# A change to a kernel

A Trainium2 kernel in raw Bass. Each change is traced through the code before it is run; then its result is given, and at the end why.

## The inputs

From the reference program:

~~~python
D_MODEL = 1024
BATCH = 1
SEQ = 512
DEPTH = 1
RET_HEADS = 8
RET_DK = 64
RET_DV = 128
RET_CHUNK = 128
DIFF_HEADS = 8
DIFF_DK = 64
DIFF_DV = 2 * DIFF_DK
Q_BLOCK = 128
EPS = 1e-6
RET_QK = RET_HEADS * RET_DK
RET_V = RET_HEADS * RET_DV
DIFF_QK = DIFF_HEADS * 2 * DIFF_DK
DIFF_V = DIFF_HEADS * DIFF_DV
IN_SPLITS = (RET_QK, RET_QK, RET_V, RET_V, DIFF_QK, DIFF_QK, DIFF_V, DIFF_V, D_MODEL, D_MODEL)
N_IN = 2 * RET_QK + 2 * RET_V + 2 * DIFF_QK + 2 * DIFF_V + 2 * D_MODEL
D_MIX = D_MODEL
A_HEAD_DIM = 64
A_HEADS = (D_MIX // 2) // A_HEAD_DIM
A_WIDTH = A_HEADS * A_HEAD_DIM
DILATED_PATTERNS = ((128, 1), (512, 4), (2048, 16))
BLOCK = 128
B_HEADS = 8
QK_NOPE_DIM = 64
QK_ROPE_DIM = 32
V_HEAD_DIM = (D_MIX - A_WIDTH) // B_HEADS
B_WIDTH = B_HEADS * V_HEAD_DIM
Q_LORA_RANK = 256
KV_LORA_RANK = 128
ROPE_THETA = 10000.0
REL_BUCKETS = 32
REL_MAX_DISTANCE = 2048
IN_COLS = sum(IN_SPLITS_2)
_drawn_inputs = setup_inputs
def setup_inputs(seed=0):
    out = dict(first_inputs(seed))
    for name, value in second_inputs(seed + 1).items():
        if name != "x":
            out[name + "_2"] = value
    return out
def setup_inputs(seed=0):
    import zlib
    import numpy as np
    out = dict(_drawn_inputs(seed))
    spreads = {}
    factors = {'norm_g': 3.206,
     'ret_norm_g': 8.0,
     'diff_q_norm_g': 8.0,
     'diff_k_norm_g': 8.0,
     'diff_lq1': 200.0,
     'diff_lk1': 53.648,
     'diff_lq2': 8.0,
     'diff_lk2': 8.0,
     'diff_sub_norm_g': 8.0,
     'rel_bias_2': 8.0,
     'norm_gain_2': 6.105,
     'a_q_gain_2': 8.0,
     'a_k_gain_2': 8.0,
     'q_c_gain_2': 8.0,
     'kv_c_gain_2': 8.0,
     'qn_gain_2': 8.0,
     'qr_gain_2': 8.0,
     'kn_gain_2': 8.0,
     'kr_gain_2': 8.0}
    for name, (base, spread) in spreads.items():
        noise = np.random.default_rng([zlib.crc32(name.encode()), seed]).standard_normal(out[name].shape)
        drawn = base * np.exp(spread * noise) if base else spread * noise
        out[name] = __import__('jax').numpy.asarray(drawn.astype(out[name].dtype))
    for name, factor in factors.items():
        out[name] = (out[name] * factor).astype(out[name].dtype)
    return out
~~~

## The kernel

This version passes the check below. Parts that the changes do not touch are left out, as marked.

~~~python
from contextlib import ExitStack
import numpy as np
import concourse.bass as bass
from concourse import mybir
F32 = mybir.dt.float32
F32R = mybir.dt.float32r
I32 = mybir.dt.int32
ALU = mybir.AluOpType
ACT = mybir.ActivationFunctionType
AX = mybir.AxisListType
P = 128
S = 512
D = 1024
TT = S // P
KD = D // P
# ... lines 16 to 21 left out
QL, KVL, ROPE, NOPE = 256, 128, 32, 64
# ... lines 23 to 25 left out
RAW_SLOTS, CHUNK = 2, 2
SPLIT_SLOTS = 4
NCOL = 44
# ... lines 29 to 33 left out
def plan():
    g = []
    g += [("w_in", 512 * i, 512, KD, "copy", 512 * i) for i in range(4)]
    g += [("w_in", 7168 + 512 * i, 512, KD, "tanh", 512 * i) for i in range(2)]
    g += [("w_in", 2048 + 512 * i, 512, KD, "gate", 512 * i) for i in range(2)]
    g += [("ret_w_o", 512 * i, 512, KD, "mix", 512 * i) for i in range(2)]
    for i in range(2):
        g += [("w_in", 3072 + 1024 * j + 512 * i, 512, KD, "copy", 1024 * j + 512 * i) for j in range(3)]
        g += [("w_in", 6144 + 512 * i, 512, KD, "gate_d", 512 * i)]
    g += [("w_in", 8192 + 512 * i, 512, KD, "tanh", 512 * i) for i in range(2)]
# ... lines 44 to 53 left out
GROUPS = plan()
NG = len(GROUPS)
NK = [g[3] for g in GROUPS]
SLAB0 = [sum(NK[:i]) for i in range(NG)]
GROUP_OF = [g for g in range(NG) for _ in range(NK[g])]
CHUNKS = [(g, k, min(CHUNK, NK[g] - k)) for g in range(NG) for k in range(0, NK[g], CHUNK)]
CHUNK_OF = [c for c, (_, _, n) in enumerate(CHUNKS) for _ in range(n)]
CHUNK_START = [SLAB0[g] + k for g, k, _ in CHUNKS]
BY_ACT = [g[4] in ("copy", "copykv", "tanh") for g in GROUPS]
G_RET_OUT, G_DIFF_OUT, G_OUT, G_LAYER2, G_UQ, G_UKV, G_OUT2 = 8, 20, 22, 24, 27, 29, 34
# ... lines 64 to 72 stand in the diff
def diff_due(v):
    if v < DIFF_FIRST:
        return 0
# ... lines 76 to 92 left out
def in_steps(g):
    return in_diff(g) or in_heads(g)
# ... lines 95 to 107 left out
NORMED_INPUT = [g[0] in ("w_in", "w_in_2") for g in GROUPS]
def shape_constants():
    f = np.float32
    lg = np.log1p(-np.exp2(f(-5.0) - np.arange(RH, dtype=f))).astype(f)
    pos = np.arange(P, dtype=f)
    rel = pos[None, :] - pos[:, None]
    decay_t = np.where(rel[None] >= 0, np.exp(np.maximum(rel, 0)[None] * lg[:, None, None]), 0).astype(f)
    k_decay = np.exp((P - 1.0 - pos)[:, None] * lg[None]).astype(f)
    q_decay = np.exp((pos + 1.0)[:, None] * lg[None]).astype(f)
    chunk = np.exp(P * lg).astype(f)
# ... lines 118 to 124 left out
    bucket = np.where(dd < 16, dd, np.minimum(large, 31))
    count = sum(((dd % r == 0) & (dd // r <= w // r)).astype(int) for w, r in ((128, 1), (512, 4), (2048, 16)))
    valid = (d >= 0) & (count > 0)
    onehot = ((bucket[None] == np.arange(32)[:, None]) & valid[None]).astype(f)
    logc = np.where(valid, np.log(np.maximum(count, 1)), MASKED).astype(f)
    inv_freq = (10000.0 ** (-np.arange(0, ROPE, 2, dtype=np.float64) / ROPE)).astype(f)
    small = np.concatenate([k_decay, q_decay, chunk_cols, np.tile(inv_freq[None], (P, 1))], 1).astype(f)
    return {
        "c_ident": np.eye(P, dtype=f),
        "c_decay": np.ascontiguousarray(decay_t.transpose(1, 0, 2)).reshape(P, RH * P),
        "c_small": np.ascontiguousarray(small),
        "c_alibi": alibi, "c_causal": causal, "c_onehot": onehot,
        "c_logc": np.tile(logc[None], (H, 1)).astype(f),
    }
def build(nc, a):
    with ExitStack() as ctx:
        def sb(name, shape, dt, scope=ctx):
            return scope.enter_context(nc.sbuf_tensor(name, shape, dt))
        def sem(name):
            return ctx.enter_context(nc.semaphore(name))
# ... lines 145 to 149 left out
        x_sb = sb("x_sb", [P, TT, D], F32)
        hT_hi = sb("hT_hi", [P, KD, S], F32R)
        hT_lo = sb("hT_lo", [P, KD, S], F32R)
        raw = sb("raw", [P, RAW_SLOTS, CHUNK, 512], F32)
# ... lines 154 to 163 left out
            z_ret = sb("z_ret", [P, TT, 2048], F32, scope)
        sb("z_place", [P, TT, 3072], F32)
        with ExitStack() as scope:
# ... lines 167 to 172 stand in the diff
        with ExitStack() as scope:
            cT_hi = sb("cT_hi", [P, 3, S], F32R, scope)
            cT_lo = sb("cT_lo", [P, 3, S], F32R, scope)
# ... lines 176 to 182 left out
        tmp = sb("tmp", [P, 2, 512], F32)
        ident = sb("ident", [P, P], F32)
        cols_in = sb("cols_in", [P, NCOL], F32)
        cols = sb("cols", [P, NCOL], F32)
# ... lines 187 to 206 left out
        probs = sgd_sb[:, :, :].rearrange("p t d -> p (t d)").rearrange("p (n j s) -> p n j s", n=4, j=2)
        onehot = prob[0:32, 0, :, :].rearrange("p a b -> p (a b)")[:, 0:640]
        logc = prob[0:H, 1, :, :].rearrange("p a b -> p (a b)")[:, 0:640]
        bias_row = tmp[0:H, :, :].rearrange("p a b -> p (a b)")[:, 0:640]
        bias_dram = nc.dram_tensor("bias_dram", [H, 640], F32)
        Z = [ctx.enter_context(nc.psum_tensor(f"Z{i}", [P, 512], F32)) for i in range(4)]
        A = [ctx.enter_context(nc.psum_tensor(f"A{i}", [P, 512], F32)) for i in range(4)]
        kdec_c, qdec_c, chunk_c, freq_c = small[:, 0:8], small[:, 8:16], small[:, 16:20], small[:, 20:36]
        rms_ready, rms_mm, rms_in_row = sem("rms_ready"), sem("rms_mm"), sem("rms_in_row")
# ... lines 216 to 223 stand in the diff
        raw_ready = [sem("raw_ready0"), sem("raw_ready1")]
        hi_ready, lo_ready, slab_used, z_ready = sem("hi_ready"), sem("lo_ready"), sem("slab_used"), sem("z_ready")
        z_by_act, z_by_dve, th_ready, th_used = sem("z_by_act"), sem("z_by_dve"), sem("th_ready"), sem("th_used")
        t_ready, t_hi, t_lo = sem("t_ready"), sem("t_hi"), sem("t_lo")
        sq_ready, sq_used, src_ready = sem("sq_ready"), sem("sq_used"), sem("src_ready")
        acc_ready = sem("acc_ready")
        cols_ready, lam_dots, lam_exps, lam_ready = sem("cols_ready"), sem("lam_dots"), sem("lam_exps"), sem("lam_ready")
        row_mm, row_ready, o_normed = sem("row_mm"), sem("row_ready"), sem("o_normed")
        gated, head_normed = sem("gated"), sem("head_normed")
        r_t, r_turned, r_s, r_u, r_i, r_x = (sem(n) for n in ("r_t", "r_turned", "r_s", "r_u", "r_i", "r_x"))
        r_kf, r_pf, r_sf = sem("r_kf"), sem("r_pf"), sem("r_sf")
        r_xe, r_o, q_zeros, q_latent = sem("r_xe"), sem("r_o"), sem("q_zeros"), sem("q_latent")
        qk_t, qk_out, bias_r = sem("qk_t"), sem("qk_out"), sem("bias_r")
        s_mm, s_max, s_exp, s_comb = sem("s_mm"), sem("s_max"), sem("s_exp"), sem("s_comb")
        s_inv, s_scaled = sem("s_inv"), sem("s_scaled")
        gd_tanh, o_squared = sem("gd_tanh"), sem("o_squared")
        p_t, p_out, o_mm, o_out = sem("p_t"), sem("p_out"), sem("o_mm"), sem("o_out")
        trig_in, trig, latent = sem("trig_in"), sem("trig"), sem("latent")
        dve_chain, pool_chain = sem("dve_chain"), sem("pool_chain")
# ... lines 243 to 249 left out
        def slab_freed(eng, s):
            g = GROUP_OF[s]
            if s == SLAB0[g] + NK[g] - 1:
# ... lines 253 to 256 left out
        def tanh_of(g):
            return sgd_sb if g > G_DIFF else sg_sb
        def diff_qk_bank(w, i):
            return A[2] if w else A[2 + i]
        def diff_probs(j, n, w):
            return x_sb[:, n % 4, 512 * j:512 * j + w]
# ... lines 263 to 271 left out
        turn_dst = {"h": (hT_hi, hT_lo), "o": (oT_hi, oT_lo)}
        turn_src = {"x": x_sb, "o": o_sb, "m": m_sb}
        def turn_gain(g, k):
            c = TURNED[g][2]
            return cols[:, 41:42] if c == 41 else cols[:, c + k:c + k + 1]
# ... lines 277 to 298 left out
        def pair_split(p):
            return (cT_hi[:, p, :], cT_lo[:, p, :]) if p < 3 else (hT_hi[:, p, :], hT_lo[:, p, :])
        block = ctx.enter_context(nc.Block())
        @block.sync
        def _(sp):
            def chunk(c):
                g, k, n = CHUNKS[c]
                name, col, width = GROUPS[g][0:3]
                if c >= RAW_SLOTS:
# ... lines 308 to 332 stand in the diff
                    sp.dma_start(bias_dram[:, :], bias_row).then_inc(row_out, 16)
                    sp.wait_ge(row_out, 16)
                if g == G_DIFF_OUT + 1 and k == 0:
                    sp.wait_ge(p_t, 4 * H)
                    sp.wait_ge(s_comb, 4 * H)
                    for t in range(TT):
                        sp.dma_start(x_sb[:, t, :], a["x"][0, P * t:P * (t + 1), :]).then_inc(x_again, 16)
                if g == G_LAYER2 and k == 0:
                    sp.wait_ge(bias_r, H)
                    sp.dma_start(dist[:, :], a["c_causal"]).then_inc(causal_in, 16)
                for p, at in enumerate(((G_LAYER2 + 1, 0), (G_LAYER2 + 1, 0), (G_GATES, 4), (G_GATES + 1, 0))):
                    if (g, k) == at:
                        if p < 2:
                            sp.wait_ge(s_max, 8 * H)
                            sp.wait_ge(rms_ready, 2)
                        else:
                            sp.wait_ge(h_max, 8 * (p - 1))
                        for j in range(2):
# ... lines 351 to 353 left out
                            sp.dma_start(head_bias(slot), shifted).then_inc(dil_in[slot], 16)
                chunk(c)
            for i in range(2):
                for t in range(TT):
                    sp.wait_ge(z_by_dve, dve_evacs[NG - 2 + i] + t + 1)
                    sp.dma_start(a["out"][0, P * t:P * (t + 1), 512 * i:512 * i + 512],
                                 x_sb[:, t, 512 * i:512 * i + 512]).then_inc(out_done, 16)
            sp.wait_ge(out_done, 16 * 2 * TT)
        @block.scalar
        def _(act):
            count = {"t": 0, "th": 0, "acc": 0}
# ... lines 365 to 371 stand in the diff
                         raw[:, c % RAW_SLOTS, s - CHUNK_START[c], 0:width]).then_inc(hi_ready, 1)
            def take(g, t):
                _, _, width, _, kind, arg = GROUPS[g]
                if kind != "gateT":
                    act.wait_ge(z_ready, 4 * g + t + 1)
                if kind == "copy":
                    if g == G_RET_OUT + 2 and t == 0:
                        act.wait_ge(z_by_dve, dve_evacs[G_RET_OUT + 2])
                    if NORMED_INPUT[g]:
                        layer = int(g >= G_LAYER2)
                        act.wait_ge(rms_ready, layer + 1)
                        act.activation((z_ret if g < G_RET else z_sb)[:, t, arg:arg + width], Z[t][:, 0:width], ACT.Copy,
                                       scale=rms[:, layer, 0, t:t + 1]).then_inc(z_by_act, 1)
                    else:
                        act.copy(z_sb[:, t, arg:arg + width], Z[t][:, 0:width]).then_inc(z_by_act, 1)
                elif kind == "copykv":
                    act.copy(m_sb[:, t, arg:arg + width], Z[t][:, 0:width]).then_inc(z_by_act, 1)
                elif kind == "tanh":
                    act.activation(tanh_of(g)[:, t, arg:arg + width], Z[t][:, :], ACT.Tanh,
                                   scale=rms[:, 0, 1, t:t + 1]).then_inc(z_by_act, 1)
                elif kind == "gate_d":
                    if t >= 2:
                        act.wait_ge(z_by_dve, dve_evacs[g] + t - 1)
                    elif g == G_DIFF:
# ... lines 396 to 398 left out
                    act.activation(tmp[:, t % 2, :], Z[t][:, :], ACT.Tanh,
                                   scale=rms[:, 0, 1, t:t + 1]).then_inc(gd_tanh, 1)
                elif kind in ("gate", "gateT"):
                    if count["th"] >= 2:
                        act.wait_ge(th_used, count["th"] - 1)
                    if kind == "gateT":
                        act.wait_ge(z_by_dve, dve_evacs[g] + t + 1)
                        act.activation(tmp[:, t % 2, :], gateT[:, arg // P + t, :], ACT.Tanh,
                                       scale=0.5).then_inc(th_ready, 1)
                    else:
                        act.activation(tmp[:, t % 2, :], Z[t][:, :], ACT.Tanh,
                                       scale=rms[:, 0, 1, t:t + 1]).then_inc(th_ready, 1)
                    count["th"] += 1
            def turned(dst, gain):
# ... lines 413 to 423 stand in the diff
            def retention(stage):
                def turned_q(p):
                    act.wait_ge(r_t, turn_job("q", p) + 1)
                    for hh in range(2):
                        rows = slice(RDK * hh, RDK * (hh + 1))
                        last = act.copy(ret_queries(p)[rows, hh, :], A[2][rows, :])
                    last.then_inc(r_turned, 1)
                def turned_k(p):
                    act.wait_ge(r_t, turn_job("k", p) + 1)
                    act.activation(kT[:, p % 2, :], A[2][:, :], ACT.Copy, scale=RDK ** -0.5).then_inc(r_turned, 1)
# ... lines 434 to 452 left out
            def diff_queries(w):
                act.wait_ge(qk_t, 2 * w + 1)
                act.activation(qT[:, w % 2, :], diff_qk_bank(w, 0)[:, :], ACT.Copy,
                               scale=cols[:, 35:36]).then_inc(qk_out, 1)
            def diff_keys(w):
                act.wait_ge(qk_t, 2 * w + 2)
                act.activation(kT[:, w % 2, :], diff_qk_bank(w, 1)[:, :], ACT.Copy,
                               scale=cols[:, 36:37]).then_inc(qk_out, 1)
# ... lines 461 to 482 left out
            def heads_turned(p, c):
# ... lines 484 to 487 left out
                act.activation((kT if c % 2 else qT)[0:K, slot, :], bank[0:K, :], ACT.Copy, scale=gain).then_inc(h_qk, 1)
            def heads():
                N = 4 * H
                def pair_raw(p):
                    act.wait_ge(h_o, 4 * p + 4)
                    act.copy(o_raw(p), A[3][:, :]).then_inc(pair_out, 1)
# ... lines 494 to 499 left out
                def exps(n, j):
                    w = P * (n % 4 + 1)
                    act.wait_ge(h_max, 2 * n + j + 1)
                    act.activation(probs[:, n % 4, j, 0:w], probs[:, n % 4, j, 0:w], ACT.Exp, bias=nmax[:, j, n:n + 1],
                                   scale=-1.0, accum_out=rsum[:, n, j:j + 1]).then_inc(h_exp, 1)
# ... lines 505 to 522 left out
            def heads_slot(g, k, steps):
                v = TT * (KD * (g - G_VALUES) + k)
                hi(SLAB0[g] + k + 3)
# ... lines 526 to 528 left out
                for t in range(TT):
                    for _ in range(heads_due(v + t) - heads_due(v + t - 1)):
# ... lines 531 to 533 left out
            def diff_slot(g, k, steps):
                s, v = SLAB0[g] + k, TT * (KD * (g - G_DIFF0) + k)
                hi(s + 3)
# ... lines 537 to 539 left out
                if g + 1 in EARLY and k >= 4:
                    turned(turn_dst[TURNED[g + 1][1]][0][:, k - 4, :], turn_gain(g + 1, k - 4))
                for t in range(TT):
                    for _ in range(diff_due(v + t) - diff_due(v + t - 1)):
# ... lines 544 to 557 stand in the diff
                        take(g - 1, t)
                    if n > 2:
                        hi(SLAB0[g] + 2)
# ... lines 561 to 573 left out
                if g:
                    if g - 1 == G_LAT:
                        act.wait_ge(z_by_act, act_evacs[g])
                        for t in range(TT):
                            for i, (c0, c1) in enumerate(((0, 256), (256, 384), (384, 416))):
                                act.activation(tmp[:, 0, 0:c1 - c0], z_sb[:, t, Z_CQ + c0:Z_CQ + c1], ACT.Square,
# ... lines 580 to 584 left out
                    if g - 1 == G_CT:
                        for k in range(3):
                            turned(cT_hi[:, k, :], cols[:, 32 + k:33 + k])
                        act.wait_ge(rms_mm, 1)
# ... lines 589 to 605 stand in the diff
                        retention(k // 2 - 1)
                    if g + 1 in EARLY and k >= 4:
                        turned(turn_dst[TURNED[g + 1][1]][0][:, k - 4, :], turn_gain(g + 1, k - 4))
                    if g in TURNED and k < 7:
                        turned(dst[:, k + 1, :], turn_gain(g, k + 1))
        @block.gpsimd
        def _(pool):
# ... lines 613 to 618 left out
            def lo(s):
# ... lines 620 to 622 left out
                pool.tensor_tensor(w_lo[:, s % SPLIT_SLOTS, 0:width],
                                   raw[:, c % RAW_SLOTS, s - CHUNK_START[c], 0:width],
                                   w_hi[:, s % SPLIT_SLOTS, 0:width], ALU.subtract).then_inc(lo_ready, 1)
            def square(src, width, buf=bias):
# ... lines 627 to 630 left out
                if len(src.shape) == 3:
                    dst = dst.rearrange("p (t e) -> p t e", t=src.shape[1])
                pool.tensor_tensor(dst, src, src, ALU.mult).then_inc(sq_ready, 1)
                count["sq"] += 1
            def retention(stage):
                def decayed_keys(p):
                    if p >= 2:
                        pool.wait_ge(r_u, p - 1)
                    for hh in range(2):
                        h = 2 * p + hh
                        last = pool.tensor_scalar(kd_f[:, p % 2, :, RDK * hh:RDK * (hh + 1)],
                                                  z_ret[:, 0:3, 512 + RDK * h:512 + RDK * (h + 1)],
# ... lines 643 to 648 stand in the diff
                    decayed_keys(1)
                for p in range(1, RH // 2 + 1) if stage == KD else ():
                    if p + 1 < RH // 2:
# ... lines 652 to 656 left out
            def latent_square(q):
# ... lines 658 to 662 left out
                else:
                    t, half = divmod(i, 2)
                    square(z_sb[:, t, Z_QLAT + 384 * half:Z_QLAT + 384 * (half + 1)], 384, squares_2)
            def latent_queries(step):
# ... lines 667 to 669 left out
                half = ROPE // 2
                t1, t2 = rope[:, :, :, 0:half], rope[:, :, :, half:ROPE]
                spare = m_sb[:, :, :].rearrange("p t (h e) -> p t h e", h=H)
                a1, a2 = spare[:, :, :, 0:half], spare[:, :, :, half:ROPE]
                sin = sin_k.unsqueeze(2).broadcast_to([P, TT, H, half])
                cos = cos_k.unsqueeze(2).broadcast_to([P, TT, H, half])
                t = step % TT
                if step < 3 * TT:
                    if step < TT:
                        q, f = q4[:, t, :, 0:NOPE], rstd[:, 8 * t:8 * t + 8].unsqueeze(2).broadcast_to([P, H, NOPE])
                    elif step < 2 * TT:
# ... lines 681 to 685 left out
                out, x, y, op = ((a1, t1, sin, ALU.mult), (a2, t2, sin, ALU.mult), (t1, t1, cos, ALU.mult),
                                 (t2, t2, cos, ALU.mult), (t1, t1, a2, ALU.subtract), (t2, t2, a1, ALU.add))[step - 3 * TT]
# ... lines 688 to 714 left out
            def heads():
                N = 4 * H
                def scale(n, j):
# ... lines 718 to 729 left out
                def low(n):
                    if n in SPLIT_STEP:
# ... lines 732 to 734 left out
                        pool.tensor_tensor(lo_, o_raw(p), hi_, ALU.subtract).then_inc(pair_lo, 1)
# ... lines 736 to 775 left out
            for g in range(NG + 1):
# ... lines 777 to 795 left out
                for k in range(3, n):
                    lo(SLAB0[g] + k)
                    if g == G_RET and k < KD - 1:
                        retention(k)
                    if g and g - 1 in HEAD_NORM and k < 7:
                        c0, t = HEAD_NORM[g - 1], k - 3
                        pool.wait_ge(z_by_act, act_evacs[g - 1] + t + 1)
                        square(z_sb[:, t, c0:c0 + 512], 512, squares_2 if g >= G_LAYER2 else bias)
        @block.vector
        def _(dve):
# ... lines 806 to 828 left out
                    dve.engine_nop().then_inc(latent, 1)
            def turned(dst_lo, dst_hi, gain):
                dve.wait_ge(t_hi, count["t"] + 1)
# ... lines 832 to 837 stand in the diff
                                       ALU.mult, ALU.add))
                rsqrt(TT)
                link(dve.tensor_copy(rms[:, layer, 0, :], rstd[:, 0:TT]))
                dve.tensor_scalar(rms[:, layer, 1, :], rstd[:, 0:TT], 0.5, None, ALU.mult).then_inc(rms_ready, 1)
# ... lines 842 to 860 left out
            def head_norm(c0, squares):
                for t in range(TT):
                    head_sums(t, squares)
                for _ in head_scale(c0):
                    pass
            def take(g, t):
                _, _, width, _, kind, arg = GROUPS[g]
# ... lines 868 to 870 left out
                if kind == "gate_d":
                    dve.wait_ge(gd_tanh, arg // 512 * TT + t + 1)
                    if g == G_DIFF and t == 0:
                        dve.wait_ge(t_lo, TURN0[G_RET_OUT] + KD)
                    dve.scalar_tensor_tensor(o_sb[:, t, arg:arg + 512], tmp[:, t % 2, :], 1.0, zt, ALU.add,
# ... lines 876 to 892 left out
                elif kind == "mixadd":
# ... lines 894 to 897 left out
                    dve.tensor_tensor(m, m, tmp[:, t % 2, :], ALU.add).then_inc(gated, 1)
# ... lines 899 to 947 left out
            def retention():
                def states(p):
# ... lines 950 to 952 left out
                    for c in range(3):
                        src = (A[3], A[3], A[2])[c]
# ... lines 955 to 999 left out
            def diff():
                N = 4 * H
                for n in range(N + 4):
# ... lines 1003 to 1016 left out
                    if 0 <= n - LAG < N:
# ... lines 1018 to 1022 left out
                        dve.tensor_copy(pT[:, 0, m % 2, 0:wm], A[2][:, 0:wm]).then_inc(p_out, 1)
# ... lines 1024 to 1060 left out
            def heads():
# ... lines 1062 to 1076 left out
                def turned_probs(m, j):
# ... lines 1078 to 1081 left out
                    dve.tensor_copy(pT[:, m % 2, j, 0:w], A[2][:, 0:w]).then_inc(h_pt_out, 1)
# ... lines 1083 to 1116 left out
            def rotate(view, heads, cos, sin, scr):
                half = ROPE // 2
# ... lines 1119 to 1130 left out
            def latent_start():
# ... lines 1132 to 1162 left out
                rotate(k_rope.unsqueeze(2), 1, cos_k, sin_k, tmp)
# ... lines 1164 to 1175 left out
            def latent_norms():
# ... lines 1177 to 1185 left out
                    link(dve.tensor_copy(k4[:, t, :, NOPE:MLA_K],
                                         k_rope[:, t, :].unsqueeze(1).broadcast_to([P, H, ROPE])))
                    yield
# ... lines 1189 to 1195 stand in the diff
            link(dve.tensor_scalar(cols[:, 37:38], cols_in[:, 37:38], DK ** -0.5, None, ALU.mult))
            link(dve.tensor_scalar(cols[:, 39:40], cols_in[:, 39:40], MLA_K ** -0.5, None, ALU.mult))
            dve.engine_nop().then_inc(cols_ready, 1)
# ... lines 1199 to 1203 left out
            for g in range(NG):
                if in_diff(g):
                    for k in range(KD):
                        diff_slot(g, k, steps, norms)
                    continue
                if in_heads(g):
# ... lines 1210 to 1221 stand in the diff
                        turned(d_lo[:, k, :], d_hi[:, k, :], turn_gain(g + 1, k))
# ... lines 1223 to 1228 stand in the diff
                                                      ALU.mult, ALU.add, lam[:, i:i + 1]))
                    dve.engine_nop().then_inc(lam_dots, 1)
                    for part in (ret_queries(0), ret_queries(1)):
# ... lines 1232 to 1238 left out
                    link(dve.tensor_tensor(bias_row[:, 0:512], A[0][0:H, :], logc[:, 0:512], ALU.add))
                    dve.tensor_tensor(bias_row[:, 512:640], A[1][0:H, 0:128], logc[:, 512:640],
                                      ALU.add).then_inc(row_ready, 1)
                if g == G_RET:
                    dve.wait_ge(lam_exps, 1)
                    link(dve.tensor_tensor(lam[:, 1:2], lam[:, 3:4], lam[:, 2:3], ALU.subtract))
# ... lines 1245 to 1249 left out
                if g == G_CT:
                    for k in range(3):
                        turned(cT_lo[:, k, :], cT_hi[:, k, :], cols[:, 32 + k:33 + k])
                if g in HEAD_NORM:
                    head_norm(HEAD_NORM[g], squares_2 if g >= G_LAYER2 else bias)
        @block.tensor
        def _(pe):
# ... lines 1257 to 1261 left out
            def turn(src, k):
                q = count["t"]
                if q >= 4:
                    pe.wait_ge(t_lo, q - 3)
                for t in range(TT):
                    last = pe.transpose(A[q % 4][:, P * t:P * (t + 1)], src[:, t, P * k:P * (k + 1)], ident[:, :])
# ... lines 1268 to 1414 left out
            def heads_turn(p, c):
# ... lines 1416 to 1419 left out
                src = head_source(p, c)
# ... lines 1421 to 1426 left out
            def heads():
# ... lines 1428 to 1441 left out
                def turn_probs(m, j):
# ... lines 1443 to 1445 left out
                    for kb in range(m % 4 + 1):
                        kk = slice(P * kb, P * (kb + 1))
                        last = pe.transpose(A[2][:, kk], probs[:, m % 4, j, kk], ident[:, :])
                    last.then_inc(h_pt, 1)
                    last_turn.append((h_pt_out, 2 * m + j + 1))
                def outputs(m):
# ... lines 1452 to 1457 left out
                    for kb in range(i + 1):
                        kk = slice(P * kb, P * (kb + 1))
                        for j in range(2):
                            last = pe.matmul(A[3][64 * j:64 * (j + 1), P * i:P * (i + 1)], head_values(p, j, kb),
# ... lines 1462 to 1481 left out
                    yield
                yield
# ... lines 1484 to 1492 stand in the diff
                    elif g == G_OUT:
                        pe.wait_ge(gated, 4 * (half + 1))
                    else:
                        pe.wait_ge(z_by_dve, dve_evacs[G_OUT] + 4 * (half + 1))
                if g == G_DIFF_OUT and k == 3:
                    pe.wait_ge(o_out, H)
                turn(turn_src[TURNED[g][0]], k)
            def project(g):
                _, _, width, nk, kind, _ = GROUPS[g]
                if G_RET_OUT <= g < G_RET_OUT + 2 or G_DIFF_OUT <= g < G_DIFF_OUT + 2:
                    a_hi, a_lo, k0 = oT_hi, oT_lo, 0
                elif G_UQ <= g < G_UKV + 2:
                    a_hi, a_lo, k0 = cT_hi, cT_lo, 0 if g < G_UKV else 2
                else:
                    a_hi, a_lo, k0 = hT_hi, hT_lo, 0
                for k in range(4 if g in TURNED and g not in EARLY else 0):
# ... lines 1509 to 1514 stand in the diff
                        pe.wait_ge(pair_lo, k + 1)
                    if g >= G_OUT2:
                        a_hi, a_lo = (cT_hi, cT_lo) if k < 3 else (hT_hi, hT_lo)
# ... lines 1518 to 1529 left out
                    if g + 1 in EARLY and k >= 4:
# ... lines 1531 to 1533 left out
                    for t in range(TT):
# ... lines 1535 to 1545 left out
                        elif t == TT - 1:
                            last.then_inc(slab_used, 1)
                        if in_diff(g):
                            v = TT * (KD * (g - G_DIFF0) + k) + t
                            for _ in range(diff_due(v) - diff_due(v - 1)):
                                next(steps)
                        if in_heads(g):
                            v = TT * (KD * (g - G_VALUES) + k) + t
                            for _ in range(heads_due(v) - heads_due(v - 1)):
# ... lines 1555 to 1567 stand in the diff
                if g == G_RET:
                    retention(KD)
                    pe.wait_ge(r_o, RH)
                if g == G_CT:
# ... lines 1572 to 1583 stand in the diff
    nc = bacc.Bacc("TRN2", target_bir_lowering=False, num_devices=1, dynamic_dma_scratch_size=1024)
    get = lambda n: np.ascontiguousarray(inputs[n])
    tiles = lambda n: get(n).reshape(-1, P).T
    twice = lambda n: np.concatenate([get(n).reshape(-1, 1)] * 2, 0)
    ones = lambda n: np.ones((n, 1), np.float32)
    cols = np.concatenate([
        tiles("norm_g"), tiles("ret_norm_g"), tiles("diff_sub_norm_g"), tiles("norm_gain_2"), tiles("q_c_gain_2"),
        tiles("kv_c_gain_2"), twice("diff_q_norm_g"), twice("diff_k_norm_g"), twice("a_q_gain_2"), twice("a_k_gain_2"),
        np.concatenate([get("qn_gain_2").reshape(-1, 1), ones(64)]),
# ... lines 1593 to 1599 stand in the diff
        "rel_bias_2": get("rel_bias_2"),
        **{n: get(n)[0] for n in ("w_in", "ret_w_o", "diff_w_o", "w_out", "w_in_2", "w_uq_2", "w_ukv_2", "w_out_2")},
        **shape_constants(),
# ... lines 1603 to 1609 left out
~~~

## The check

Each version is built for the chip and then run in the instruction-level simulator with its race detector on. The run must end, and the outputs must be finite and agree with the reference within bounds. A version can fail by a data race, a semaphore race, a deadlock, NaN or inf, wrong values, a read of memory that it has not written, or a refusal by the build. The simulator fills memory that was never written with NaN and refuses most reads of bytes that still belong to an earlier tile.

## Change 1, to the kernel above

~~~diff
--- before.py
+++ after.py
@@ -64,9 +64,12 @@
 G_ROW, G_LAM, G_RET0, G_RET, G_LAT, G_CT, G_VALUES, G_GATES = 1, 2, 3, 4, 24, 26, 31, 32
 G_QD, G_DIFF, G_DIFF0, G_DIFF1 = 10, 13, 13, 19
 HEAD_NORM = {10: 0, 11: 1024, 14: 512, 15: 1536, 25: 0, 26: 512}
-TURNED = {0: ("x", "h", 0), G_RET_OUT: ("o", "o", 8), G_DIFF_OUT: ("o", "o", 16), G_OUT: ("m", "h", 41),
+TURNED = {G_RET_OUT: ("o", "o", 8), G_DIFF_OUT: ("o", "o", 16), G_OUT: ("m", "h", 41),
           G_LAYER2: ("x", "h", 24)}
 TURN0 = {g: KD * i for i, g in enumerate(TURNED)}
+TURN_LAT = KD * len(TURNED)
+XT_DMA = [0, 1, 2, 2, 3, 3, 4, 4]
+WARM = 8
 EARLY = (G_RET_OUT, G_DIFF_OUT, G_OUT)
 SQUARES = RH + TT * (len(HEAD_NORM) + 3)
 DIFF_FIRST, DIFF_SECOND, DIFF_THIRD, DIFF_LAST = 10, 116, 160, 208
@@ -167,6 +170,7 @@
             decay = sb("decay", [P, RH, P], F32, scope)
         m_sb = sb("m_sb", [P, TT, D], F32)
         sgd_sb = sb("sgd_sb", [P, TT, D], F32)
+        xT = sgd_sb[:, :, :].rearrange("p t d -> p (t d)").rearrange("p (k s) -> p k s", k=KD)
         gateT = o_sb[:, :, :].rearrange("p t d -> p (t d)").rearrange("p (k s) -> p k s", k=KD)
         qT = sb("qT", [P, 4, S], F32)
         kT = sb("kT", [P, 4, S], F32)
@@ -216,8 +220,9 @@
         pair_out, pair_gated, pair_hi, pair_lo = sem("pair_out"), sem("pair_gated"), sem("pair_hi"), sem("pair_lo")
         h_turned, h_qk, h_mm, h_max, h_exp = sem("h_turned"), sem("h_qk"), sem("h_mm"), sem("h_max"), sem("h_exp")
         h_inv, h_scaled, h_pt, h_pt_out, h_o = sem("h_inv"), sem("h_scaled"), sem("h_pt"), sem("h_pt_out"), sem("h_o")
-        x_loaded = [sem("x_loaded0"), sem("x_loaded1")]
-        c_loaded, d_loaded = sem("c_loaded"), sem("d_loaded")
+        x_loaded, w_first, x_hi, x_lo = sem("x_loaded"), sem("w_first"), sem("x_hi"), sem("x_lo")
+        xt_loaded = [sem(f"xt_loaded{i}") for i in range(5)]
+        g_loaded, c_loaded, d_loaded, warm = sem("g_loaded"), sem("c_loaded"), sem("d_loaded"), sem("warm")
         x_again, causal_in, row_out = sem("x_again"), sem("causal_in"), sem("row_out")
         dil_in = [sem(f"dil_in{i}") for i in range(4)]
         out_done = sem("out_done")
@@ -308,25 +313,36 @@
                     sp.wait_ge(lo_ready, CHUNK_START[c - RAW_SLOTS] + CHUNKS[c - RAW_SLOTS][2])
                 src = a[name][P * k:P * (k + n), col:col + width].rearrange("(s p) c -> p s c", p=P)
                 sp.dma_start(raw[:, c % RAW_SLOTS, 0:n, 0:width], src).then_inc(raw_ready[c % RAW_SLOTS], 16)
+            def x_turned(k, n):
+                src = a["xT"][P * k:P * (k + n), :].rearrange("(s p) c -> p s c", p=P)
+                sp.dma_start(xT[:, k:k + n, :], src).then_inc(xt_loaded[XT_DMA[k]], 16)
+            def first_slab(k):
+                sp.dma_start(raw[:, 0, k, :], a["w_in"][P * k:P * (k + 1), 0:512]).then_inc(raw_ready[0] if k else w_first, 16)
+            sp.dma_start(cols_in[:, :], a["cols"]).then_inc(g_loaded, 16)
+            x_turned(0, 1)
+            first_slab(0)
+            x_turned(1, 1)
+            first_slab(1)
+            x_turned(2, 2)
+            chunk(1)
+            x_turned(4, 2)
+            x_turned(6, 2)
             sp.dma_start(ident[:, :], a["c_ident"]).then_inc(c_loaded, 16)
-            sp.dma_start(cols_in[:, :], a["cols"]).then_inc(c_loaded, 16)
             sp.dma_start(small[:, :], a["c_small"]).then_inc(c_loaded, 16)
-            for half in range(2):
-                for t in range(TT):
-                    sp.dma_start(x_sb[:, t, 512 * half:512 * half + 512],
-                                 a["x"][0, P * t:P * (t + 1), 512 * half:512 * half + 512]).then_inc(x_loaded[half], 16)
-                if half == 0:
-                    chunk(0)
-            chunk(1)
+            chunk(2)
+            for t in range(TT):
+                sp.dma_start(x_sb[:, t, :], a["x"][0, P * t:P * (t + 1), :]).then_inc(x_loaded, 16)
+            chunk(3)
             sp.dma_start(onehot, a["c_onehot"]).then_inc(d_loaded, 16)
             sp.dma_start(logc, a["c_logc"]).then_inc(d_loaded, 16)
             sp.dma_start(rel_b[:, :], a["rel_bias_2"]).then_inc(d_loaded, 16)
             sp.dma_start(decay[:, :, :], a["c_decay"].rearrange("p (h n) -> p h n", h=RH)).then_inc(d_loaded, 16)
+            chunk(4)
             sp.dma_start(dist[:, :], a["c_alibi"]).then_inc(d_loaded, 16)
             sp.dma_start(rope_g[:, :, :], a["rope_gains"].to_broadcast([P, 2, ROPE])).then_inc(d_loaded, 16)
             sp.dma_start(lam_v[:, :, :], a["lam_vectors"].to_broadcast([P, 4, DK])).then_inc(d_loaded, 16)
             sp.dma_start(pos_i[:, :], a["positions"]).then_inc(d_loaded, 16)
-            for c in range(2, len(CHUNKS)):
+            for c in range(5, len(CHUNKS)):
                 g, k, n = CHUNKS[c]
                 if g == G_LAM and k == 6:
                     sp.wait_ge(row_ready, 1)
@@ -365,7 +381,10 @@
             def hi(s):
                 g, c = GROUP_OF[s], CHUNK_OF[s]
                 width = GROUPS[g][2]
-                act.wait_ge(raw_ready[c % RAW_SLOTS], 16 * (c // RAW_SLOTS + 1))
+                if s == 0:
+                    act.wait_ge(w_first, 16)
+                else:
+                    act.wait_ge(raw_ready[c % RAW_SLOTS], 16 * (c // RAW_SLOTS + 1))
                 if s >= SPLIT_SLOTS:
                     slab_freed(act, s - SPLIT_SLOTS)
                 act.copy(w_hi[:, s % SPLIT_SLOTS, 0:width],
@@ -413,11 +432,14 @@
                 act.wait_ge(t_ready, count["t"] + 1)
                 act.activation(dst, A[count["t"] % 4][:, :], ACT.Copy, scale=gain).then_inc(t_hi, 1)
                 count["t"] += 1
+            def x_high(k):
+                act.wait_ge(xt_loaded[XT_DMA[k]], 16)
+                act.activation(hT_hi[:, k, :], xT[:, k, :], ACT.Copy, scale=cols_in[:, k:k + 1]).then_inc(x_hi, 1)
             def row_squares(layer):
                 for t in range(TT):
                     if layer:
                         act.wait_ge(z_by_dve, dve_evacs[G_LAYER2])
-                        act.wait_ge(t_lo, 32)
+                        act.wait_ge(t_lo, TURN0[G_LAYER2])
                     c = 4 * layer + t
                     act.activation(o_sb[:, t, :], x_sb[:, t, :], ACT.Square,
                                    accum_out=acc[:, c:c + 1]).then_inc(acc_ready, 1)
@@ -544,14 +566,16 @@
                         next(steps)
                     if k == KD - 1:
                         take(g, t)
+            act.wait_ge(g_loaded, 16)
+            for k in range(3):
+                x_high(k)
+                hi(k)
             act.wait_ge(cols_ready, 1)
             act.activation(cols[:, 35:36], cols_in[:, 35:36], ACT.Copy, scale=DK ** -0.5)
             steps, head_steps = diff(), heads()
             for g in range(NG + 1):
                 n = NK[g] if g < NG else 0
-                for k in range(0 if g and in_steps(g - 1) else min(n, 2)):
-                    if g == 0:
-                        turned(hT_hi[:, k, :], turn_gain(g, k))
+                for k in range(0 if g == 0 or in_steps(g - 1) else min(n, 2)):
                     hi(SLAB0[g] + k)
                 if g and not in_steps(g - 1):
                     for t in range(TT):
@@ -589,17 +613,17 @@
                         act.copy(rms_row[:, :], A[3][:, :]).then_inc(rms_in_row, 1)
                 if g in TURNED:
                     dst = turn_dst[TURNED[g][1]][0]
-                    for k in range(2 if g == 0 else 4, 4) if g in (0, *EARLY) else range(4):
+                    for k in range(0 if g in EARLY else 4):
                         turned(dst[:, k, :], turn_gain(g, k))
+                    if g == G_LAYER2:
+                        row_squares(1)
+                for k in range(3, n):
                     if g == 0:
-                        hi(SLAB0[g] + 2)
-                    if g in (0, G_LAYER2):
-                        if g == 0:
-                            act.wait_ge(x_loaded[0], 16 * TT)
-                            act.wait_ge(x_loaded[1], 16 * TT)
-                        row_squares(int(g > 0))
-                for k in range(3, n):
+                        x_high(k)
                     hi(SLAB0[g] + k)
+                    if g == 0 and k == 5:
+                        act.wait_ge(x_loaded, 16 * TT)
+                        row_squares(0)
                     if g == G_RET and k < KD - 1:
                         retention(k)
                     if g == G_RET0 and k in (5, 7):
@@ -643,6 +667,7 @@
                                                   kdec_c[:, h:h + 1], 0.125, ALU.mult, ALU.mult)
                     last.then_inc(r_kf, 1)
                 if stage == 0:
+                    pool.wait_ge(c_loaded, 32)
                     pool.wait_ge(z_by_act, 16)
                     decayed_keys(0)
                 if stage == 3:
@@ -832,6 +857,10 @@
                 dve.scalar_tensor_tensor(dst_lo, A[count["t"] % 4][:, :], gain, dst_hi,
                                          ALU.mult, ALU.subtract).then_inc(t_lo, 1)
                 count["t"] += 1
+            def x_low(k):
+                dve.wait_ge(x_hi, k + 1)
+                dve.scalar_tensor_tensor(hT_lo[:, k, :], xT[:, k, :], cols_in[:, k:k + 1], hT_hi[:, k, :],
+                                         ALU.mult, ALU.subtract).then_inc(x_lo, 1)
             def row_rms(layer):
                 dve.wait_ge(acc_ready, TT * (layer + 1))
                 link(dve.tensor_scalar(rs_a[:, 0:TT], acc[:, TT * layer:TT * (layer + 1)], 1.0 / D, EPS,
@@ -1189,7 +1218,8 @@
                 for part in range(4):
                     query_norms(part)
                     yield
-            dve.wait_ge(c_loaded, 48)
+            dve.memset(tmp[:, 0, 0:256], 0.0).then_inc(warm, 1)
+            dve.wait_ge(g_loaded, 16)
             link(dve.tensor_copy(cols[:, :], cols_in[:, :]))
             link(dve.tensor_scalar(cols[:, 8:16], cols_in[:, 8:16], 0.5, None, ALU.mult))
             link(dve.tensor_scalar(cols[:, 16:24], cols_in[:, 16:24], 1.0 - LAM_INIT, 0.5, ALU.mult, ALU.mult))
@@ -1210,12 +1240,16 @@
                     for k in range(KD):
                         heads_slot(g, k, head_steps, norms2, gates)
                     continue
+                if g == 0:
+                    for k in range(KD):
+                        x_low(k)
+                    row_rms(0)
                 if g in TURNED:
                     d_hi, d_lo = turn_dst[TURNED[g][1]]
                     for k in range(4 if g in EARLY else 0, KD):
                         turned(d_lo[:, k, :], d_hi[:, k, :], turn_gain(g, k))
-                        if k == 3 and g in (0, G_LAYER2):
-                            row_rms(int(g > 0))
+                        if k == 3 and g == G_LAYER2:
+                            row_rms(1)
                 if g + 1 in EARLY:
                     d_hi, d_lo = turn_dst[TURNED[g + 1][1]]
                     for k in range(4):
@@ -1223,6 +1257,7 @@
                 for t in range(TT):
                     take(g, t)
                 if g == G_ROW:
+                    dve.wait_ge(c_loaded, 32)
                     dve.wait_ge(d_loaded, 16 * 8)
                     for i in range(2):
                         link(dve.tensor_tensor_reduce(rs_b[:, 0:DK], lam_v[:, 2 * i, :], lam_v[:, 2 * i + 1, :], 1.0, 0.0,
@@ -1484,9 +1519,7 @@
             def turn_when_ready(g, k):
                 half = k // 4
                 if k % 4 == 0:
-                    if g == 0:
-                        pe.wait_ge(x_loaded[half], 16 * TT)
-                    elif g == G_RET_OUT:
+                    if g == G_RET_OUT:
                         pe.wait_ge(th_used, 4 * (half + 1))
                     elif g == G_DIFF_OUT:
                         pe.wait_ge(o_normed, 4 * (half + 2))
@@ -1509,6 +1542,8 @@
                     turn_when_ready(g, k)
                 for k in range(nk):
                     s = SLAB0[g] + k
+                    if g == 0:
+                        pe.wait_ge(x_lo, k + 1)
                     if g in TURNED:
                         pe.wait_ge(t_lo, TURN0[g] + k + 1)
                     if g == G_OUT2:
@@ -1555,13 +1590,15 @@
                                 next(head_steps)
                     if g in TURNED and k < 4:
                         turn_when_ready(g, k + 4)
-            pe.wait_ge(c_loaded, 48)
+            pe.wait_ge(warm, 1)
+            for _ in range(WARM):
+                pe.matmul(A[3][:, 0:256], tmp[:, 0, 0:P], tmp[:, 0, 0:256], start=True, stop=True)
             steps, head_steps = diff(), heads()
             for g in range(NG):
                 project(g)
                 if g == G_ROW:
+                    pe.wait_ge(c_loaded, 32)
                     pe.wait_ge(d_loaded, 16 * 8)
-                    pe.wait_ge(t_lo, KD)
                     pe.matmul(A[0][0:H, 0:512], rel_b[:, :], onehot[:, 0:512], start=True, stop=True)
                     pe.matmul(A[1][0:H, 0:128], rel_b[:, :], onehot[:, 512:640], start=True,
                               stop=True).then_inc(row_mm, 1)
@@ -1572,12 +1609,12 @@
                     pe.wait_ge(src_ready, 8)
                     for k in range(3):
                         turn(z_sb[:, :, Z_CQ:Z_CQ + 384], k)
-                    pe.wait_ge(t_lo, 40)
+                    pe.wait_ge(t_lo, TURN_LAT)
                     for t in range(TT):
                         last = pe.matmul(A[3][:, P * t:P * (t + 1)], rms[:, 1, 0, t:t + 1].broadcast_to([P, P]),
                                          ident[:, :], start=True, stop=True)
                     last.then_inc(rms_mm, 1)
-                    pe.wait_ge(t_lo, 43)
+                    pe.wait_ge(t_lo, TURN_LAT + 3)
 def kernel(**inputs):
     import concourse.bacc as bacc
     from concourse.bass_utils import run_bass_kernel_spmd as run
@@ -1593,7 +1630,7 @@
         np.concatenate([get("kn_gain_2").reshape(-1, 1), ones(64)]),
         np.full((P, 3), 0.5, np.float32)], 1)
     arrays = {
-        "x": get("x"), "cols": np.ascontiguousarray(cols),
+        "x": get("x"), "xT": np.ascontiguousarray(get("x")[0].T), "cols": np.ascontiguousarray(cols),
         "rope_gains": np.ascontiguousarray(np.stack([get("qr_gain_2"), get("kr_gain_2")], 1)),
         "lam_vectors": np.ascontiguousarray(np.stack([get(f"diff_{n}") for n in ("lq1", "lk1", "lq2", "lk2")], 1)),
         "positions": np.ascontiguousarray(get("positions_2").reshape(TT, P).T),
~~~

### Trace

1. The diff in order.
 - Tables: `TURNED` loses key 0; `TURN_LAT`, `XT_DMA`, `WARM` are added.
 - `xT` is a [P, 8, 512] view of `sgd_sb`.
 - Semaphores: one `x_loaded`, plus `w_first`, `x_hi`, `x_lo`, five `xt_loaded`, `g_loaded`, `warm`.
 - SP prologue: new order, chunk 0 split in two, chunks 2 to 4 hoisted.
 - Act: `hi(0)` waits on `w_first`; `x_high` is added; the layer-2 square wait is renamed; prologue and group 0 change.
 - Pool: waits for `c_loaded` at retention stage 0.
 - DVE: `x_low`, a memset of `tmp`, a `g_loaded` wait, group 0, and a `c_loaded` wait at G_ROW.
 - PE: group 0 waits on `x_lo`; eight warm matmuls go into A[3]; the `c_loaded` wait moves; `t_lo` thresholds change.
 - Host: new input `xT`.

2. Turn counts. `TURN0` becomes {8: 0, 20: 8, 22: 16, 24: 24}. Layer 2's square wait was 32 and is now `TURN0[G_LAYER2]` = 24, so it still means 24 real turns before layer 2 on top of a removed 8. `TURN_LAT` = 8·4 = 32, replacing 40, and 43 becomes 35. The printed gate_d wait `TURN0[G_RET_OUT] + KD` is 8, which the RET_OUT turns reach. Every shift is 8, so `q % 4` keeps its bank. For q = 0..3 the guard `q >= 4` now skips a wait that was `t_lo` >= 5..8 and was already met by group 0's eight turns. It gave no protection against retention's use of A, so nothing is lost.

3. Transposed input. `x_turned(0,1)`, `(1,1)`, `(2,2)`, `(4,2)`, `(6,2)` increment semaphores 0, 1, 2, 3, 4, and `XT_DMA` maps k = 0..7 to 0,1,2,2,3,3,4,4. Each semaphore has one DMA and a wait of 16. The Trainium skill's DMA page says only the full 16 means the data landed, and one semaphore per transfer meets that. The host array is [1024, 512]; `(s p) c -> p s c` gives [128, n, 512], matching `xT[:, k:k+n, :]`. `sgd_sb` holds 4·1024 = 4096 elements, which is 8·512.

4. Does anything else write `sgd_sb` while `xT` is live? Groups 4 and 5 have kind tanh, but `tanh_of(g)` picks `sgd_sb` only for g > 13. `probs` belongs to the heads. A later Act write follows a z_ready of group 0, which PE gives after `x_lo` reached 8, so DVE's reads are done. The lines that define some other views are left out; the printed ones do not collide.

5. Chunk 0. `first_slab(0)` increments `w_first`; `first_slab(1)` has k = 1 and increments `raw_ready[0]` by 16. `hi(0)` waits `w_first` 16, `hi(1)` waits `raw_ready[0]` 16·(0+1), `hi(2)` waits `raw_ready[1]` 16. Chunk 2 brings `raw_ready[0]` to 32 and `hi(4)` wants 32. Could chunk 2's increment meet `hi(1)`'s wait? `chunk(2)` first waits `lo_ready` 2, and `lo(1)` reads `w_hi` of slab 1, written by `hi(1)`. Pool's own wait lines are left out; its use of Act's result needs `hi_ready`, which follows both raw waits. A Pool wait on `raw_ready[0]` for slab 0 would also be met by slab 1.

6. Does SP's new order deadlock? Everything Act needs for `x_high(0..7)` is issued before `chunk(2)`, as are slabs 0 to 3. `chunk(2)` needs lo 2; Act's prologue gives hi 0, 1, 2 without needing x. The x loads follow. `chunk(3)` needs lo 4, hence `hi(3)` from the k = 3 trip. `hi(4)` and `hi(5)` need slabs 0 and 1 used: PE needs `x_lo` 1 and 2 from DVE, which needs `x_hi` 1 and 2, already given. After `hi(5)`, `row_squares(0)` waits `x_loaded` 64, and its four DMAs precede `chunk(3)`. `chunk(4)` needs lo 6. `hi(6)` and `hi(7)` need chunk 3 and slabs 2 and 3 used. No cycle appears. The later loop from c = 5 skips only (0,4), (0,6) and (1,0), none of which has a printed side action.

7. Is any slab converted twice or missed? Group 0 gets 0..2 in the prologue, `range(0)` in the loop, and 3..7 afterwards. The `hi(SLAB0[g] + 2)` beside `take(g - 1, t)` sits under `if g and not in_steps(g - 1)`, so group 0 does not repeat it. For EARLY groups the new `range(0)` equals the old `range(4, 4)`; for layer 2 it remains `range(4)` followed by `row_squares(1)`.

8. DVE group 0: `x_low(k)` waits `x_hi` k + 1, k = 0, 4, 7 giving 1, 5, 8. Its reads are `xT`, ordered through Act's DMA wait, `hT_hi`, under `x_hi`, and `cols_in`, under `g_loaded`. Columns 0..7 are `norm_g`, the same gain as before. Both tensor inputs start at partition 0. Then `row_rms(0)` needs `acc_ready` 4, produced between Act's k = 5 and k = 6 trips. `rms_ready` becomes 1; Act's `take(0, 0)` waits for it after `x_high(7)`. Act never waits on `rms_ready` before giving `x_hi` 8, so this closes. PE's `x_lo` k + 1 also covers `hT_hi`, because `x_lo` follows `x_hi`.

9. Removed waits on constants. `cols_in` moved to `g_loaded` 16. `c_loaded` now has ident and small: 32, matching all waits. PE's first ident use is retention at group 4, after its G_ROW wait. Pool's `kdec_c` use has a direct wait. DVE waits at G_ROW before row and lambda work; Act's later stages follow DVE signals such as `lam_dots`. `d_loaded` has onehot, logc, rel_b, decay, dist, rope_g, lam_v and pos_i: 8·16 = 128, unchanged. Lines 1199 to 1203 of DVE setup are left out and may not be guessed at.

10. Warm matmuls. DVE writes `tmp[:, 0, 0:256]`, increments `warm`, and PE waits 1. Stationary is 128 x 128, moving 128 x 256, output 1 KiB in one bank, fp32. Could a later writer of `tmp` overtake the reads? `bias_row` is written on DVE after PE's row matmuls; Act's gate tanh first comes at group 6 after z_ready. The Trainium skill says matmuls complete in program order, so both follow the warm reads. A[3] has no reader until PE rewrites it, and later groups begin with start.

11. G_ROW drops `t_lo` KD, which protected A[0] and A[1] from group-0 turns. Those turns no longer exist, so A[0] and A[1] have no pending reader. The x load to `x_sb` is ordered before later DVE writes through `x_loaded`, Act's squares and `acc_ready`; PE no longer reads `x_sb` there.

12. The riskiest new access is DVE and Act reading `xT` inside `sgd_sb` before a transfer lands; `act.wait_ge(xt_loaded[XT_DMA[k]], 16)` followed by `dve.wait_ge(x_hi, k + 1)` closes it. The split chunk count and all shifted thresholds agree. No fault was found; residual doubt lies in omitted uses of `small` or of `sgd_sb` views. The forecast is a pass.

Verdict before the run: it passes the check (chance of passing: 88 in 100).

### Result

The version passed the check. It also gave the right result on a Trainium2 chip.

## Why change 1 passed

A near version failed with a semaphore race:

~~~text
SemaphoreRace: Activation (I-381) waits for semaphore $118 xt_loaded >= 16, which can be met by SP (I-53) (incremented it to 16) and also by SP (I-59) (incremented it to 64): on hardware the wait may pass after either.
~~~

From that version to this one:

~~~diff
--- before.py
+++ after.py
@@ -69,5 +69,5 @@
 TURN0 = {g: KD * i for i, g in enumerate(TURNED)}
 TURN_LAT = KD * len(TURNED)
-XT_DMAS = [1, 2, 3, 3, 4, 4, 5, 5]
+XT_DMA = [0, 1, 2, 2, 3, 3, 4, 4]
 WARM = 8
 EARLY = (G_RET_OUT, G_DIFF_OUT, G_OUT)
@@ -221,5 +221,6 @@
         h_turned, h_qk, h_mm, h_max, h_exp = sem("h_turned"), sem("h_qk"), sem("h_mm"), sem("h_max"), sem("h_exp")
         h_inv, h_scaled, h_pt, h_pt_out, h_o = sem("h_inv"), sem("h_scaled"), sem("h_pt"), sem("h_pt_out"), sem("h_o")
-        x_loaded, xt_loaded, x_hi, x_lo = sem("x_loaded"), sem("xt_loaded"), sem("x_hi"), sem("x_lo")
+        x_loaded, w_first, x_hi, x_lo = sem("x_loaded"), sem("w_first"), sem("x_hi"), sem("x_lo")
+        xt_loaded = [sem(f"xt_loaded{i}") for i in range(5)]
         g_loaded, c_loaded, d_loaded, warm = sem("g_loaded"), sem("c_loaded"), sem("d_loaded"), sem("warm")
         x_again, causal_in, row_out = sem("x_again"), sem("causal_in"), sem("row_out")
@@ -315,7 +316,7 @@
             def x_turned(k, n):
                 src = a["xT"][P * k:P * (k + n), :].rearrange("(s p) c -> p s c", p=P)
-                sp.dma_start(xT[:, k:k + n, :], src).then_inc(xt_loaded, 16)
+                sp.dma_start(xT[:, k:k + n, :], src).then_inc(xt_loaded[XT_DMA[k]], 16)
             def first_slab(k):
-                sp.dma_start(raw[:, 0, k, :], a["w_in"][P * k:P * (k + 1), 0:512]).then_inc(raw_ready[0], 16)
+                sp.dma_start(raw[:, 0, k, :], a["w_in"][P * k:P * (k + 1), 0:512]).then_inc(raw_ready[0] if k else w_first, 16)
             sp.dma_start(cols_in[:, :], a["cols"]).then_inc(g_loaded, 16)
             x_turned(0, 1)
@@ -381,8 +382,8 @@
                 g, c = GROUP_OF[s], CHUNK_OF[s]
                 width = GROUPS[g][2]
-                if c == 0:
-                    act.wait_ge(raw_ready[0], 16 * (s + 1))
+                if s == 0:
+                    act.wait_ge(w_first, 16)
                 else:
-                    act.wait_ge(raw_ready[c % RAW_SLOTS], 16 * (c // RAW_SLOTS + 1 + (c % RAW_SLOTS == 0)))
+                    act.wait_ge(raw_ready[c % RAW_SLOTS], 16 * (c // RAW_SLOTS + 1))
                 if s >= SPLIT_SLOTS:
                     slab_freed(act, s - SPLIT_SLOTS)
@@ -433,5 +434,5 @@
                 count["t"] += 1
             def x_high(k):
-                act.wait_ge(xt_loaded, 16 * XT_DMAS[k])
+                act.wait_ge(xt_loaded[XT_DMA[k]], 16)
                 act.activation(hT_hi[:, k, :], xT[:, k, :], ACT.Copy, scale=cols_in[:, k:k + 1]).then_inc(x_hi, 1)
             def row_squares(layer):
~~~

The easiest place to break was the stream of `xT` loads. Five DMAs leave SP with slab loads between them but no wait, and Act consumes their pieces one at a time. Here `.then_inc(xt_loaded[XT_DMA[k]], 16)` gives each its own semaphore, and `act.wait_ge(xt_loaded[XT_DMA[k]], 16)` can be met only by that transfer.

The near version put all five on one `xt_loaded` and waited for `16 * XT_DMAS[k]`, that is 16, 32, 48, 64 and 80. The message reports the wait for 16, so the reader is likely `x_high(0)`. I-53, to 16, is likely `x_turned(0, 1)`; I-59, to 64, is likely `x_turned(4, 2)`, the fourth load. The checker's rule for equal increments such as these is that one which a wait did not count must be ordered after that wait, or after the increments the wait counted; the five loads had neither order.

The Trainium skill's page "DMA: Bandwidth & Descriptors" gives the hardware reason: up to 16 SDMA engines finish independently, so a later transfer's completions can fill the count while an earlier one is unfinished. Act could then read unlanded bytes of `xT`. No chip run of the near version is shown.

`w_first` likewise separates slab 0 from slab 1, which both counted on `raw_ready[0]` before. That pair is not in the message. The next load on that semaphore, `chunk(2)`, waits for `lo_ready` 2 first.

The trace in hindsight. Step 3 decided it: five DMAs, five semaphores, each waited at 16. Step 5 adds the matching split of chunk 0. Recounted and right: `TURN_LAT` 32, layer 2's threshold 24, `raw_ready[0]` at 32 for `hi(4)`, `d_loaded` 128, `c_loaded` 32.

Step 9 says "PE's first ident use is retention at group 4". The PE lines are left out, and the printed Act code already calls `retention` at `G_RET0`, group 3, so the use likely starts by then. That is still after the `G_ROW` wait at group 1, so the conclusion stands.

Steps 4, 5 and 9 leave doubts on omitted view, Pool and setup lines. The pass settles these for the checker; the separate chip run gave the right result.

To carry over. When a load is split into several DMAs consumed piece by piece, check that each piece in flight has its own semaphore, or that the next DMA is issued only after the earlier wait has passed or after the increments it counts have arrived; without such an order, rising thresholds on one shared semaphore do not identify which transfer landed.
